# A change to a kernel

A Trainium2 kernel in Tile for eight cores. Each change is traced through the code before it is run; then its result is given, and at the end why.

## The inputs

From the reference program:

~~~python
D_MODEL = 1024
BATCH = 1
SEQ = 1024
DEPTH = 2
N_MIXERS = 2
RMS_EPS = 1e-6
SB_HEADS = 8
SB_HEAD_DIM = D_MODEL // SB_HEADS
SB_WIDTH = SB_HEADS * SB_HEAD_DIM
Q_BLOCK = 128
HG_HEAD_K = 128
HG_HEADS = D_MODEL // HG_HEAD_K
HG_HEAD_V = D_MODEL // HG_HEADS
HG_KEY_WIDTH = HG_HEADS * HG_HEAD_K
HG_VALUE_WIDTH = HG_HEADS * HG_HEAD_V
CHUNK = 64
kernel_name = "hybrid_stickbreaking_hgrn2_trunk"
_drawn_inputs = setup_float32
def setup_float32(seed: int = 0) -> dict:
    key = jax.random.key(0)
    ks = jax.random.split(key, 12)
    n_a = (DEPTH + 1) // 2
    n_b = DEPTH // 2
    def normal(k, shape, scale):
        return jax.random.normal(k, shape, jnp.float32) * scale
    return {
        "x": normal(ks[0], (BATCH, SEQ, D_MODEL), 1.0),
        "sb_norm": 1.0 + normal(ks[1], (n_a, D_MODEL), 0.02),
        "sb_w_in": normal(ks[2], (n_a, D_MODEL, 4 * SB_WIDTH), D_MODEL ** -0.5),
        "sb_q_gain": 1.0 + normal(ks[3], (n_a, SB_HEAD_DIM), 0.02),
        "sb_k_gain": 1.0 + normal(ks[4], (n_a, SB_HEAD_DIM), 0.02),
        "sb_w_out": normal(ks[5], (n_a, SB_WIDTH, D_MODEL), SB_WIDTH ** -0.5),
        "hg_norm": 1.0 + normal(ks[6], (n_b, D_MODEL), 0.02),
        "hg_w_in": normal(ks[7], (n_b, D_MODEL, 2 * HG_KEY_WIDTH + 2 * HG_VALUE_WIDTH), D_MODEL ** -0.5),
        "hg_o_gain": 1.0 + normal(ks[8], (n_b, HG_HEAD_V), 0.02),
        "hg_w_out": normal(ks[9], (n_b, HG_VALUE_WIDTH, D_MODEL), HG_VALUE_WIDTH ** -0.5),
        "hg_lb_logits": normal(ks[10], (DEPTH, HG_KEY_WIDTH), 0.1),
    }
def setup_float32(seed=0):
    import zlib
    import numpy as np
    out = dict(_drawn_inputs(seed))
    spreads = {}
    factors = {'sb_norm': 4.118,
     'sb_q_gain': 8.0,
     'sb_k_gain': 8.0,
     'hg_norm': 3.879,
     'hg_o_gain': 5.51,
     'hg_lb_logits': 8.0}
    for name, (base, spread) in spreads.items():
        noise = np.random.default_rng([zlib.crc32(name.encode()), seed]).standard_normal(out[name].shape)
        drawn = base * np.exp(spread * noise) if base else spread * noise
        out[name] = __import__('jax').numpy.asarray(drawn.astype(out[name].dtype))
    for name, factor in factors.items():
        out[name] = (out[name] * factor).astype(out[name].dtype)
    return out
def setup_inputs():
    return {k: jnp.asarray(v).astype(jnp.bfloat16) for k, v in setup_float32(0).items()}
~~~

## The kernel

This version passes the check below.

~~~python
import contextlib
import numpy as np
import ml_dtypes
import concourse.bass as bass
from concourse import mybir
BF = mybir.dt.bfloat16
F32 = mybir.dt.float32
F16 = mybir.dt.float16
U16 = mybir.dt.uint16
ALU = mybir.AluOpType
AF = mybir.ActivationFunctionType
NPBF = ml_dtypes.bfloat16
EPS = 1e-6
SEQ = 1024
LEVELS = (1, 2, 4, 8, 16, 32, 64)
PIECES = ((0, 2), (2, 2), (4, 2), (6, 1), (7, 1))
def input_shard_spec():
    eight = ("core_a", "core_b", "hbm")
    return {
        "sb_w_out": (None, None, eight),
        "hg_w_out": (None, None, eight),
        "hg_lb_logits": (None, eight),
    }
def level_masks():
    m = np.zeros((128, len(LEVELS), 64), np.float32)
    s = np.arange(128)
    for li, b in enumerate(LEVELS):
        odd = np.concatenate([np.arange(o, o + b) for o in range(b, 128, 2 * b)])
        m[:, li, :] = (s[:, None] // b + 1 == odd[None, :] // b) & ((s[:, None] // b) % 2 == 0)
    return m.reshape(128, -1)
def interleave(*streams):
    left = [[s, n, 0] for s, n in streams]
    while left:
        left.sort(key=lambda e: (e[2] + 0.5) / e[1])
        e = left[0]
        e[2] += 1
        try:
            next(e[0])
        except StopIteration:
            left.remove(e)
def kernel(tc, ins, outs):
    nc = tc.nc
    out = outs[0]
    pe, act, dve, pool, sp = nc.tensor, nc.scalar, nc.vector, nc.gpsimd, nc.sync
    with contextlib.ExitStack() as st:
        cst = st.enter_context(tc.sbuf_pool(name="cst", bufs=1))
        big = st.enter_context(tc.sbuf_pool(name="big", bufs=1))
        wk = st.enter_context(tc.sbuf_pool(name="wk", bufs=2))
        pZ = st.enter_context(tc.psum_pool(name="pZ", bufs=1))
        pT = st.enter_context(tc.psum_pool(name="pT", bufs=1))
        pO = st.enter_context(tc.psum_pool(name="pO", bufs=1))
        pX = st.enter_context(tc.psum_pool(name="pX", bufs=3))
        pY = st.enter_context(tc.psum_pool(name="pY", bufs=2))
        def const(name, arr, eng, dt):
            t = cst.tile(list(arr.shape), dt, name=name)
            eng.dma_start(out=t[:], in_=nc.inline_tensor(arr, name="tab_" + name)[:])
            return t
        pid = sp.partition_id()
        x = ins["x"][0]
        xt = [big.tile([128, 1024], BF, name="xt%d" % b, tag="xt%d" % (b % 6)) for b in range(8)]
        eye = np.eye(128, dtype=np.float32)
        IB = const("IB", eye.astype(NPBF), sp, BF)
        G = cst.tile([32, 128], BF, name="G")
        dve.memset(G[:], 0.0)
        act.dma_start(out=G[0:8, :], in_=ins["sb_norm"][0].rearrange("(k p) -> k p", p=128))
        act.dma_start(out=G[8:16, :], in_=ins["hg_norm"][0].rearrange("(k p) -> k p", p=128))
        act.dma_start(out=G[16:17, :], in_=ins["sb_q_gain"][:, :])
        act.dma_start(out=G[17:18, :], in_=ins["sb_k_gain"][:, :])
        act.dma_start(out=G[18:19, :], in_=ins["hg_o_gain"][:, :])
        act.dma_start(out=G[19:21, :], in_=ins["hg_lb_logits"][:, :])
        sp.dma_start(out=xt[0][:], in_=x[0:128, :])
        W1r = big.tile([128, 8, 4, 128], BF, name="W1r", tag="Wr")
        w1v = ins["sb_w_in"][0].rearrange("(k p) (j c) -> p k j c", p=128, j=4)
        for k in range(8):
            sp.dma_start(out=W1r[:, k], in_=w1v[:, k, :, bass.ds(pid * 128, 128)])
        for b in range(1, 8):
            sp.dma_start(out=xt[b][:], in_=x[b * 128:b * 128 + 128, :])
        neg = np.where(np.arange(128)[None, :] >= np.arange(128)[:, None], -1e30, 0.0)
        NEG = const("NEG", neg.astype(np.float32).astype(NPBF), sp, BF)
        xc = big.tile([128, 8, 128], BF, name="xc")
        sp.dma_start(out=xc[:], in_=x.rearrange("(b p) d -> p b d", p=128)[:, :, bass.ds(pid * 128, 128)])
        Wo1 = big.tile([128, 8, 128], BF, name="Wo1")
        sp.dma_start(out=Wo1[:], in_=ins["sb_w_out"][0].rearrange("(k p) c -> p k c", p=128))
        W2r = big.tile([128, 8, 4, 128], BF, name="W2r", tag="Wr")
        w2v = ins["hg_w_in"][0].rearrange("(k p) (j c) -> p k j c", p=128, j=4)
        for k in range(8):
            sp.dma_start(out=W2r[:, k], in_=w2v[:, k, :, bass.ds(pid * 128, 128)])
        LM = const("LM", level_masks().astype(NPBF), sp, BF)
        Wo2 = big.tile([128, 8, 128], BF, name="Wo2")
        sp.dma_start(out=Wo2[:], in_=ins["hg_w_out"][0].rearrange("(k p) c -> p k c", p=128))
        mh = cst.tile([128, 8], F32, name="mh")
        dve.memset(mh[:], -0.5)
        onesb = cst.tile([128, 1], BF, name="onesb")
        dve.memset(onesb[:], 1.0)
        ones32 = cst.tile([128, 128], F32, name="ones32")
        dve.memset(ones32[:], 1.0)
        oga = [big.tile([128, 8, n * 128], BF, name="oga%d" % p) for p, (_, n) in enumerate(PIECES)]
        u2a = [big.tile([128, 8, n * 130], U16, name="u2a%d" % p) for p, (_, n) in enumerate(PIECES)]
        o2a = [big.tile([128, 8, n * 128], BF, name="o2a%d" % p) for p, (_, n) in enumerate(PIECES)]
        oua = [big.tile([128, 8, n * 128], BF, name="oua%d" % p) for p, (_, n) in enumerate(PIECES)]
        msg = [big.tile([128, n * 130], U16, name="msg%d" % p) for p, (_, n) in enumerate(PIECES)]
        cc = st.enter_context(tc.collective(
            replica_groups=[list(range(8))], sems=4 * len(PIECES),
            shared_outs=[t[:] for t in oga + u2a + o2a + oua]))
        semq = list(cc.sems)
        def gather(dst, src):
            s = semq.pop(0)
            inc = cc.remote_dma_broadcast_einops(dst, src, remote_sem=s, repeat="R p f -> S p R f")
            cc.wait_inc(s, inc, acquire=[dst])
        def rstd(ss, n, cols, tag):
            m = wk.tile([128, cols], F32, name="rm" + tag)
            dve.tensor_scalar(m[:], ss, 1.0 / n, EPS, ALU.mult, ALU.add)
            r = wk.tile([128, cols], F32, name="rr" + tag)
            pool.tensor_tensor(r[:], m[:], mh[:, 0:cols], ALU.pow)
            return r
        I16 = cst.tile([128, 128], F16, name="I16")
        dve.tensor_copy(I16[:], IB[:])
        I32 = cst.tile([128, 128], F32, name="I32")
        act.copy(I32[:], IB[:])
        pgn = pT.tile([128, 32], BF, name="pgn", tag="T")
        pe.transpose(pgn[:], G[:], IB[0:32, 0:32])
        gf = cst.tile([128, 32], F32, name="gf")
        dve.tensor_copy(gf[:], pgn[:])
        ld = cst.tile([128, 2], F32, name="ld")
        dve.tensor_tensor(ld[:, 0:1], gf[:, 20:21], gf[:, 19:20], ALU.subtract)
        dve.tensor_tensor(ld[:, 1:2], gf[:, 19:20], gf[:, 20:21], ALU.subtract)
        lb = cst.tile([128, 2], F32, name="lb")
        act.activation(lb[:], ld[:], AF.Sigmoid)
        W1 = big.tile([128, 8, 512], F16, name="W1")
        W2 = big.tile([128, 8, 512], F16, name="W2")
        def scale_w(dst, src, g0):
            for k in range(8):
                dve.tensor_scalar(dst[:, k, :], src[:, k].rearrange("p j c -> p (j c)"),
                                  gf[:, g0 + k:g0 + k + 1], None, ALU.mult)
        xT = [big.tile([128, 8, 128], BF, name="xT%d" % b) for b in range(8)]
        rx = {}
        qT = big.tile([128, SEQ], F16, name="qT")
        kT = big.tile([128, SEQ], F16, name="kT")
        V = big.tile([128, 8, 128], BF, name="V")
        scale = 128.0 ** -0.5
        def prep(b):
            px = pX.tile([128, 8, 128], BF, name="px", tag="X")
            for k in range(8):
                pe.transpose(px[:, k, :], xt[b][:, k * 128:(k + 1) * 128], IB[:])
            dve.tensor_copy(xT[b][:, 0:4, :], px[:, 0:4, :])
            act.copy(xT[b][:, 4:8, :], px[:, 4:8, :])
            jx = wk.tile([128, 1024], BF, name="jx")
            ssx = wk.tile([128, 1], F32, name="ssx")
            act.activation(jx[:], xt[b][:], AF.Square, accum_out=ssx[:])
            m = wk.tile([128, 1], F32, name="rmx")
            dve.tensor_scalar(m[:], ssx[:], 1.0 / 1024, EPS, ALU.mult, ALU.add)
            rx[b] = big.tile([128, 1], F32, name="rx%d" % b)
            pool.tensor_tensor(rx[b][:], m[:], mh[:, 0:1], ALU.pow)
        silg = {}
        def proj1(b):
            pj = pX.tile([128, 512], F32, name="pj", tag="X")
            for k in range(8):
                pe.matmul(pj[:], lhsT=xT[b][:, k, :], rhs=W1[:, k, :], start=k == 0, stop=k == 7)
            yield
            r = rx[b]
            ssq = wk.tile([128, 2], F32, name="ssq")
            jk = wk.tile([128, 256], BF, name="jk")
            for i in range(2):
                act.activation(jk[:, i * 128:i * 128 + 128], pj[:, i * 128:i * 128 + 128], AF.Square,
                               scale=r[:], accum_out=ssq[:, i:i + 1])
            qk = wk.tile([128, 256], F16, name="qk")
            dve.tensor_scalar(qk[:], pj[:, 0:256], r[:], None, ALU.mult)
            sg = wk.tile([128, 128], F16, name="sg")
            act.activation(sg[:], pj[:, 384:512], AF.Sigmoid, scale=r[:])
            act.activation(V[:, b, :], pj[:, 256:384], AF.Copy, scale=r[:])
            rq = rstd(ssq[:], 128, 2, "q")
            yield
            silg[b] = big.tile([128, 128], F16, name="silg%d" % b)
            dve.scalar_tensor_tensor(silg[b][:], pj[:, 384:512], r[:], sg[:], ALU.mult, ALU.mult)
            dg = wk.tile([128, 2, 128], F16, name="dg")
            pt = pY.tile([128, 2, 128], F32, name="pt", tag="Y")
            for i in range(2):
                dve.tensor_scalar(dg[:, i, :], I16[:], rq[:, i:i + 1], None, ALU.mult)
                pe.matmul(pt[:, i, :], lhsT=qk[:, i * 128:i * 128 + 128], rhs=dg[:, i, :], start=True, stop=True)
            sl = slice(b * 128, b * 128 + 128)
            act.activation(qT[:, sl], pt[:, 0, :], AF.Copy, scale=gf[:, 16:17])
            dve.tensor_scalar(kT[:, sl], pt[:, 1, :], gf[:, 17:18], None, ALU.mult)
            yield
        def attend(b, og):
            L = (b + 1) * 128
            C = wk.tile([128, SEQ], F32, name="C")
            P = wk.tile([128, SEQ + 1], F32, name="P")
            w = wk.tile([128, SEQ], BF, name="w")
            wT = wk.tile([128, SEQ], BF, name="wT")
            dve.memset(P[:, L:L + 1], 1.0)
            parts = [(s, min(512, L - s)) for s in range(0, L, 512)][::-1]
            for s, n in parts:
                z = pZ.tile([128, 512], F32, name="z", tag="Z")
                last = s + n == L
                pe.matmul(z[:, 0:n], lhsT=qT[:, L - 128:L], rhs=kT[:, s:s + n], start=True, stop=not last)
                if last:
                    pe.matmul(z[:, n - 128:n], lhsT=IB[:], rhs=NEG[:], start=False, stop=True)
                act.activation(C[:, s:s + n], z[:, 0:n], AF.Sigmoid, scale=-scale)
                cr = C[:, s:s + n][:, ::-1]
                dve.tensor_tensor_scan(P[:, s:s + n][:, ::-1], cr, cr, 1.0 if last else P[:, s + n:s + n + 1],
                                       ALU.mult, ALU.bypass)
                pool.tensor_tensor(w[:, s:s + n], P[:, s + 1:s + n + 1], P[:, s:s + n], ALU.subtract)
                yield
            po = pO.tile([128, 128], F32, name="po", tag="O")
            first = True
            for s, n in parts:
                pw = pT.tile([128, 512], BF, name="pw", tag="T")
                for i in range(0, n, 128):
                    pe.transpose(pw[:, i:i + 128], w[:, s + i:s + i + 128], IB[:])
                act.copy(wT[:, s:s + n], pw[:, 0:n])
                for i in range(0, n, 128):
                    blk = (s + i) // 128
                    pe.matmul(po[:], lhsT=wT[:, s + i:s + i + 128], rhs=V[:, blk, :],
                              start=first, stop=(s == 0 and i == n - 128))
                    first = False
                yield
            ot = wk.tile([128, 128], BF, name="ot")
            dve.tensor_tensor(ot[:], po[:], silg[b][:], ALU.mult)
            pgt = pT.tile([128, 128], BF, name="pgt", tag="T")
            pe.transpose(pgt[:], ot[:], IB[:])
            act.copy(og, pgt[:])
            yield
        def attention(p):
            b0, nb = PIECES[p]
            og = big.tile([128, nb * 128], BF, name="og%d" % p)
            for b in range(b0, b0 + nb):
                yield from attend(b, og[:, (b - b0) * 128:(b - b0) * 128 + 128])
            gather(oga[p][:], og[:])
            yield
        S = [big.tile([128, 128], F32, name="S%d" % i) for i in range(2)]
        S16 = [big.tile([128, 128], F16, name="SH%d" % i) for i in range(2)]
        def layer2(p):
            b0, NB = PIECES[p]
            PT = NB * 128
            ph = pX.tile([128, PT], F32, name="ph", tag="X")
            for r in range(8):
                pe.matmul(ph[:], lhsT=Wo1[:, r, :], rhs=oga[p][:, r, :], start=r == 0, stop=False)
            for i in range(NB):
                pe.matmul(ph[:, i * 128:i * 128 + 128], lhsT=xc[:, b0 + i, :], rhs=IB[:],
                          start=False, stop=i == NB - 1)
            h = msg[p][:, 0:PT].bitcast(F16)
            sqh = wk.tile([128, PT], BF, name="sqh")
            act.activation(sqh[:], ph[:], AF.Square)
            dve.tensor_copy(h, ph[:])
            yield
            pss = pY.tile([128, NB], F32, name="pss", tag="Y")
            for i in range(NB):
                pe.matmul(pss[:, i:i + 1], lhsT=sqh[:, i * 128:i * 128 + 128], rhs=onesb[:], start=True, stop=True)
            act.copy(msg[p][:, PT:].bitcast(F32), pss[:])
            gather(u2a[p][:], msg[p][:])
            yield
            ua = u2a[p][:, :, 0:PT].bitcast(F16)
            sr = wk.tile([128, NB], F32, name="sr")
            dve.tensor_reduce(sr[:], u2a[p][:, :, PT:].bitcast(F32).rearrange("p r b -> p b r"),
                              mybir.AxisListType.X, ALU.add)
            rh = rstd(sr[:], 1024, NB, "h")
            pf = pX.tile([128, 2, PT], F32, name="pf", tag="X")
            pq = pX.tile([128, 2, PT], F32, name="pq", tag="X")
            def project(dst, j):
                for k in range(8):
                    pe.matmul(dst, lhsT=W2[:, k, j * 128:j * 128 + 128], rhs=ua[:, k, :],
                              start=k == 0, stop=k == 7)
            project(pf[:, 0, :], 1)
            rd = wk.tile([128, NB, 128], F32, name="rd")
            prb = pY.tile([128, PT], F32, name="prb", tag="Y")
            for i in range(NB):
                dve.tensor_scalar(rd[:, i, :], I32[:], rh[:, i:i + 1], None, ALU.mult)
            pe.matmul(prb[:], lhsT=ones32[:], rhs=rd[:].rearrange("p b t -> p (b t)"), start=True, stop=True)
            rb = wk.tile([128, PT], F32, name="rb")
            act.copy(rb[:], prb[:])
            yield
            tf = wk.tile([128, PT], F32, name="tf")
            dve.tensor_tensor(tf[:], pf[:, 0, :], rb[:], ALU.mult)
            sf = wk.tile([128, PT], F32, name="sf")
            act.activation(sf[:], tf[:], AF.Sigmoid)
            project(pq[:, 0, :], 0)
            project(pq[:, 1, :], 3)
            yield
            T = [wk.tile([128, PT >> l], F32, name="T%d" % l) for l in range(8)]
            dve.tensor_scalar(T[0][:], sf[:], lb[:, 1:2], lb[:, 0:1], ALU.mult, ALU.add)
            QK = wk.tile([128, 2, PT], F16, name="QK")
            dve.tensor_scalar(QK[:, 1, :], T[0][:], -1.0, 1.0, ALU.mult, ALU.add)
            for l in range(7):
                tv = T[l][:].rearrange("p (n c) -> p n c", c=2)
                pool.tensor_tensor(T[l + 1][:], tv[:, :, 0], tv[:, :, 1], ALU.mult)
            tq = wk.tile([128, 2, PT], F16, name="tq")
            dve.tensor_tensor(tq[:], pq[:], rb[:].unsqueeze(1).broadcast_to([128, 2, PT]), ALU.mult)
            sq2 = wk.tile([128, 2, PT], F16, name="sq2")
            act.activation(sq2[:], tq[:], AF.Sigmoid)
            qg = wk.tile([128, 2, PT], F16, name="qg")
            dve.tensor_tensor(qg[:], tq[:], sq2[:], ALU.mult)
            q0 = qg[:, 0, :]
            dve.tensor_tensor(QK[:, 0, :], q0, T[0][:], ALU.mult)
            yield
            for i in range(NB):
                for k in range(8):
                    pe.matmul(pf[:, 1, i * 128:i * 128 + 128], lhsT=ua[:, k, i * 128:i * 128 + 128],
                              rhs=W2[:, k, 256:384], start=k == 0, stop=k == 7)
            iv = wk.tile([128, PT], F16, name="iv")
            for i in range(NB):
                act.activation(iv[:, i * 128:i * 128 + 128], pf[:, 1, i * 128:i * 128 + 128], AF.Copy,
                               scale=rh[:, i:i + 1])
            yield
            ps = [pX.tile([128, 7, 64], F32, name="ps", tag="X") for _ in range(NB)]
            pd = pY.tile([128, NB, 128], F32, name="pd", tag="Y")
            for c in range(NB):
                sl = slice(c * 128, c * 128 + 128)
                pe.matmul(pd[:, c, :], lhsT=QK[:, 1, sl], rhs=q0[:, sl], start=True, stop=True)
            SD = wk.tile([128, NB, 128], BF, name="SD")
            for l, b in enumerate(LEVELS):
                for c in range(NB):
                    sl = slice(c * 128, c * 128 + 128)
                    qv = QK[:, 0, sl].rearrange("p (n c b) -> p n c b", c=2, b=b)
                    pe.matmul(ps[c][:, l, :], lhsT=QK[:, 1, sl], rhs=qv[:, :, 1, :], start=True, stop=True)
                n = PT // (2 * b)
                tv = T[l][:].rearrange("p (n c) -> p n c", c=2)
                for e in range(2):
                    v = QK[:, e, :].rearrange("p (n c b) -> p n c b", c=2, b=b)[:, :, 1 - e, :]
                    dve.tensor_tensor(v, v, tv[:, :, e].unsqueeze(2).broadcast_to([128, n, b]), ALU.mult)
                if l == 0:
                    dve.tensor_tensor(SD[:], pd[:], IB[:].unsqueeze(1).broadcast_to([128, NB, 128]), ALU.mult)
                yield
            po = pY.tile([128, PT], F32, name="po2", tag="Y")
            for c in range(NB):
                g = b0 + c
                sl = slice(c * 128, c * 128 + 128)
                SM = wk.tile([128, 7, 64], BF, name="SM")
                dve.tensor_tensor(SM[:], ps[c][:], LM[:].rearrange("p (l t) -> p l t", l=7), ALU.mult)
                pe.matmul(po[:, sl], lhsT=iv[:, sl], rhs=SD[:, c, :], start=True, stop=False)
                for l, b in enumerate(LEVELS):
                    ov = po[:, sl].rearrange("p (n c b) -> p n c b", c=2, b=b)[:, :, 1, :]
                    pe.matmul(ov, lhsT=iv[:, sl], rhs=SM[:, l, :], start=False, stop=(l == 6 and g == 0))
                if g:
                    pe.matmul(po[:, sl], lhsT=S16[g % 2][:], rhs=QK[:, 0, sl], start=False, stop=True)
                yield
                if g < 7:
                    pk = pX.tile([128, 128], F16, name="pk", tag="X")
                    pe.transpose(pk[:], QK[:, 1, sl], I16[:])
                    KT = wk.tile([128, 128], F16, name="KT")
                    act.copy(KT[:], pk[:])
                    pU = pX.tile([128, 128], F32, name="pU", tag="X")
                    pe.matmul(pU[:], lhsT=KT[:], rhs=iv[:, sl], start=True, stop=True)
                    Sn = S[(g + 1) % 2]
                    if g:
                        dve.scalar_tensor_tensor(Sn[:], S[g % 2][:], T[7][:, c:c + 1], pU[:], ALU.mult, ALU.add)
                    else:
                        dve.tensor_copy(Sn[:], pU[:])
                    act.copy(S16[(g + 1) % 2][:], Sn[:])
                    yield
            sq = wk.tile([128, PT], BF, name="sq")
            act.activation(sq[:], po[:], AF.Square)
            og2 = wk.tile([128, PT], F32, name="og2")
            dve.tensor_tensor(og2[:], po[:], qg[:, 1, :], ALU.mult)
            pn = pY.tile([128, NB], F32, name="pn", tag="Y")
            for i in range(NB):
                pe.matmul(pn[:, i:i + 1], lhsT=sq[:, i * 128:i * 128 + 128], rhs=onesb[:], start=True, stop=True)
            ro = rstd(pn[:], 128, NB, "o")
            yield
            dr = wk.tile([128, NB, 128], F32, name="dr")
            for i in range(NB):
                dve.tensor_scalar(dr[:, i, :], I32[:], ro[:, i:i + 1], None, ALU.mult)
            pr = pY.tile([128, PT], F32, name="pr", tag="Y")
            pe.matmul(pr[:], lhsT=ones32[:], rhs=dr[:].rearrange("p b t -> p (b t)"), start=True, stop=True)
            o2g = big.tile([128, PT], BF, name="o2g%d" % p)
            dve.scalar_tensor_tensor(o2g[:], og2[:], gf[:, 18:19], pr[:], ALU.mult, ALU.mult)
            gather(o2a[p][:], o2g[:])
            yield
            pz = pX.tile([128, NB, 128], F32, name="pz", tag="X")
            for i in range(NB):
                sl = slice(i * 128, i * 128 + 128)
                for rr in range(8):
                    pe.matmul(pz[:, i, :], lhsT=o2a[p][:, rr, sl], rhs=Wo2[:, rr, :], start=rr == 0, stop=False)
                pe.matmul(pz[:, i, :], lhsT=h[:, sl], rhs=I16[:], start=False, stop=True)
            ob = big.tile([128, PT], BF, name="ob%d" % p)
            act.copy(ob[:], pz[:].rearrange("p b t -> p (b t)"))
            gather(oua[p][:], ob[:])
            for i in range(NB):
                g = b0 + i
                sp.dma_start(out=out[0, g * 128:g * 128 + 128, :].rearrange("p (r c) -> p r c", c=128),
                             in_=oua[p][:, :, i * 128:i * 128 + 128])
            yield
        def load(lo, hi):
            for b in range(lo, hi):
                prep(b)
                if b == 0:
                    scale_w(W1, W1r, 0)
                yield from proj1(b)
        def run(g):
            for _ in g:
                pass
        run(load(0, 2))
        interleave((load(2, 4), 6), (attention(0), 7))
        run(load(4, 8))
        scale_w(W2, W2r, 8)
        n = len(PIECES)
        for p in range(n):
            streams = [(layer2(p), 26)]
            if p + 1 < n:
                streams.append((attention(p + 1), 14 if p + 1 < 3 else 7))
            interleave(*streams)
~~~

## The check

Each version is built for the chip and then run in the instruction-level simulator with its race detector on. The run must end, and the outputs must be finite and agree with the reference within bounds. A version can fail by a data race, a semaphore race, a deadlock, NaN or inf, wrong values, a read of memory that it has not written, or a refusal by the build. The simulator fills memory that was never written with NaN and refuses most reads of bytes that still belong to an earlier tile. Tile gives a tile its slot at its first write; tiles of one tag take their slots in the order in which the code first writes them, while other ready work may be reordered; a deadlock over slots is found when the kernel is built.

## Change 1, to the kernel above

~~~diff
--- before.py
+++ after.py
@@ -28,16 +28,24 @@
         odd = np.concatenate([np.arange(o, o + b) for o in range(b, 128, 2 * b)])
         m[:, li, :] = (s[:, None] // b + 1 == odd[None, :] // b) & ((s[:, None] // b) % 2 == 0)
     return m.reshape(128, -1)
-def interleave(*streams):
-    left = [[s, n, 0] for s, n in streams]
-    while left:
-        left.sort(key=lambda e: (e[2] + 0.5) / e[1])
-        e = left[0]
-        e[2] += 1
+def weave(streams):
+    begun, done, live = {}, {}, []
+    waiting = dict(streams)
+    while waiting or live:
+        for name in list(waiting):
+            gen, start = waiting[name]
+            t = start(done, begun)
+            if t is not None:
+                begun[name] = t
+                live.append([t, name, gen])
+                del waiting[name]
+        live.sort(key=lambda e: e[0])
+        e = live[0]
         try:
-            next(e[0])
+            e[0] += next(e[2])
         except StopIteration:
-            left.remove(e)
+            done[e[1]] = e[0]
+            live.remove(e)
 def kernel(tc, ins, outs):
     nc = tc.nc
     out = outs[0]
@@ -156,7 +164,7 @@
             pj = pX.tile([128, 512], F32, name="pj", tag="X")
             for k in range(8):
                 pe.matmul(pj[:], lhsT=xT[b][:, k, :], rhs=W1[:, k, :], start=k == 0, stop=k == 7)
-            yield
+            yield 0.9
             r = rx[b]
             ssq = wk.tile([128, 2], F32, name="ssq")
             jk = wk.tile([128, 256], BF, name="jk")
@@ -169,7 +177,7 @@
             act.activation(sg[:], pj[:, 384:512], AF.Sigmoid, scale=r[:])
             act.activation(V[:, b, :], pj[:, 256:384], AF.Copy, scale=r[:])
             rq = rstd(ssq[:], 128, 2, "q")
-            yield
+            yield 0.7
             silg[b] = big.tile([128, 128], F16, name="silg%d" % b)
             dve.scalar_tensor_tensor(silg[b][:], pj[:, 384:512], r[:], sg[:], ALU.mult, ALU.mult)
             dg = wk.tile([128, 2, 128], F16, name="dg")
@@ -180,7 +188,7 @@
             sl = slice(b * 128, b * 128 + 128)
             act.activation(qT[:, sl], pt[:, 0, :], AF.Copy, scale=gf[:, 16:17])
             dve.tensor_scalar(kT[:, sl], pt[:, 1, :], gf[:, 17:18], None, ALU.mult)
-            yield
+            yield 0.4
         def attend(b, og):
             L = (b + 1) * 128
             C = wk.tile([128, SEQ], F32, name="C")
@@ -200,7 +208,7 @@
                 dve.tensor_tensor_scan(P[:, s:s + n][:, ::-1], cr, cr, 1.0 if last else P[:, s + n:s + n + 1],
                                        ALU.mult, ALU.bypass)
                 pool.tensor_tensor(w[:, s:s + n], P[:, s + 1:s + n + 1], P[:, s:s + n], ALU.subtract)
-                yield
+                yield 0.8
             po = pO.tile([128, 128], F32, name="po", tag="O")
             first = True
             for s, n in parts:
@@ -213,20 +221,22 @@
                     pe.matmul(po[:], lhsT=wT[:, s + i:s + i + 128], rhs=V[:, blk, :],
                               start=first, stop=(s == 0 and i == n - 128))
                     first = False
-                yield
+                yield 0.8
             ot = wk.tile([128, 128], BF, name="ot")
             dve.tensor_tensor(ot[:], po[:], silg[b][:], ALU.mult)
             pgt = pT.tile([128, 128], BF, name="pgt", tag="T")
             pe.transpose(pgt[:], ot[:], IB[:])
             act.copy(og, pgt[:])
-            yield
+            yield 0.8
         def attention(p):
             b0, nb = PIECES[p]
             og = big.tile([128, nb * 128], BF, name="og%d" % p)
             for b in range(b0, b0 + nb):
+                while b not in loaded:
+                    yield 0.3
                 yield from attend(b, og[:, (b - b0) * 128:(b - b0) * 128 + 128])
             gather(oga[p][:], og[:])
-            yield
+            yield 0.1
         S = [big.tile([128, 128], F32, name="S%d" % i) for i in range(2)]
         S16 = [big.tile([128, 128], F16, name="SH%d" % i) for i in range(2)]
         def layer2(p):
@@ -242,13 +252,13 @@
             sqh = wk.tile([128, PT], BF, name="sqh")
             act.activation(sqh[:], ph[:], AF.Square)
             dve.tensor_copy(h, ph[:])
-            yield
+            yield 1.2
             pss = pY.tile([128, NB], F32, name="pss", tag="Y")
             for i in range(NB):
                 pe.matmul(pss[:, i:i + 1], lhsT=sqh[:, i * 128:i * 128 + 128], rhs=onesb[:], start=True, stop=True)
             act.copy(msg[p][:, PT:].bitcast(F32), pss[:])
             gather(u2a[p][:], msg[p][:])
-            yield
+            yield 3.0
             ua = u2a[p][:, :, 0:PT].bitcast(F16)
             sr = wk.tile([128, NB], F32, name="sr")
             dve.tensor_reduce(sr[:], u2a[p][:, :, PT:].bitcast(F32).rearrange("p r b -> p b r"),
@@ -268,14 +278,14 @@
             pe.matmul(prb[:], lhsT=ones32[:], rhs=rd[:].rearrange("p b t -> p (b t)"), start=True, stop=True)
             rb = wk.tile([128, PT], F32, name="rb")
             act.copy(rb[:], prb[:])
-            yield
+            yield 1.5
             tf = wk.tile([128, PT], F32, name="tf")
             dve.tensor_tensor(tf[:], pf[:, 0, :], rb[:], ALU.mult)
             sf = wk.tile([128, PT], F32, name="sf")
             act.activation(sf[:], tf[:], AF.Sigmoid)
             project(pq[:, 0, :], 0)
             project(pq[:, 1, :], 3)
-            yield
+            yield 1.0
             T = [wk.tile([128, PT >> l], F32, name="T%d" % l) for l in range(8)]
             dve.tensor_scalar(T[0][:], sf[:], lb[:, 1:2], lb[:, 0:1], ALU.mult, ALU.add)
             QK = wk.tile([128, 2, PT], F16, name="QK")
@@ -291,7 +301,7 @@
             dve.tensor_tensor(qg[:], tq[:], sq2[:], ALU.mult)
             q0 = qg[:, 0, :]
             dve.tensor_tensor(QK[:, 0, :], q0, T[0][:], ALU.mult)
-            yield
+            yield 1.5
             for i in range(NB):
                 for k in range(8):
                     pe.matmul(pf[:, 1, i * 128:i * 128 + 128], lhsT=ua[:, k, i * 128:i * 128 + 128],
@@ -300,7 +310,7 @@
             for i in range(NB):
                 act.activation(iv[:, i * 128:i * 128 + 128], pf[:, 1, i * 128:i * 128 + 128], AF.Copy,
                                scale=rh[:, i:i + 1])
-            yield
+            yield 1.0
             ps = [pX.tile([128, 7, 64], F32, name="ps", tag="X") for _ in range(NB)]
             pd = pY.tile([128, NB, 128], F32, name="pd", tag="Y")
             for c in range(NB):
@@ -319,10 +329,12 @@
                     dve.tensor_tensor(v, v, tv[:, :, e].unsqueeze(2).broadcast_to([128, n, b]), ALU.mult)
                 if l == 0:
                     dve.tensor_tensor(SD[:], pd[:], IB[:].unsqueeze(1).broadcast_to([128, NB, 128]), ALU.mult)
-                yield
+                yield 0.75
             po = pY.tile([128, PT], F32, name="po2", tag="Y")
             for c in range(NB):
                 g = b0 + c
+                while len(stated) < g:
+                    yield 0.2
                 sl = slice(c * 128, c * 128 + 128)
                 SM = wk.tile([128, 7, 64], BF, name="SM")
                 dve.tensor_tensor(SM[:], ps[c][:], LM[:].rearrange("p (l t) -> p l t", l=7), ALU.mult)
@@ -332,7 +344,7 @@
                     pe.matmul(ov, lhsT=iv[:, sl], rhs=SM[:, l, :], start=False, stop=(l == 6 and g == 0))
                 if g:
                     pe.matmul(po[:, sl], lhsT=S16[g % 2][:], rhs=QK[:, 0, sl], start=False, stop=True)
-                yield
+                yield 0.9
                 if g < 7:
                     pk = pX.tile([128, 128], F16, name="pk", tag="X")
                     pe.transpose(pk[:], QK[:, 1, sl], I16[:])
@@ -346,7 +358,8 @@
                     else:
                         dve.tensor_copy(Sn[:], pU[:])
                     act.copy(S16[(g + 1) % 2][:], Sn[:])
-                    yield
+                    stated.append(g)
+                    yield 0.9
             sq = wk.tile([128, PT], BF, name="sq")
             act.activation(sq[:], po[:], AF.Square)
             og2 = wk.tile([128, PT], F32, name="og2")
@@ -355,7 +368,7 @@
             for i in range(NB):
                 pe.matmul(pn[:, i:i + 1], lhsT=sq[:, i * 128:i * 128 + 128], rhs=onesb[:], start=True, stop=True)
             ro = rstd(pn[:], 128, NB, "o")
-            yield
+            yield 2.0
             dr = wk.tile([128, NB, 128], F32, name="dr")
             for i in range(NB):
                 dve.tensor_scalar(dr[:, i, :], I32[:], ro[:, i:i + 1], None, ALU.mult)
@@ -364,7 +377,7 @@
             o2g = big.tile([128, PT], BF, name="o2g%d" % p)
             dve.scalar_tensor_tensor(o2g[:], og2[:], gf[:, 18:19], pr[:], ALU.mult, ALU.mult)
             gather(o2a[p][:], o2g[:])
-            yield
+            yield 2.5
             pz = pX.tile([128, NB, 128], F32, name="pz", tag="X")
             for i in range(NB):
                 sl = slice(i * 128, i * 128 + 128)
@@ -378,23 +391,28 @@
                 g = b0 + i
                 sp.dma_start(out=out[0, g * 128:g * 128 + 128, :].rearrange("p (r c) -> p r c", c=128),
                              in_=oua[p][:, :, i * 128:i * 128 + 128])
-            yield
-        def load(lo, hi):
-            for b in range(lo, hi):
+            yield 1.0
+        def load():
+            for b in range(8):
                 prep(b)
                 if b == 0:
                     scale_w(W1, W1r, 0)
                 yield from proj1(b)
-        def run(g):
-            for _ in g:
-                pass
-        run(load(0, 2))
-        interleave((load(2, 4), 6), (attention(0), 7))
-        run(load(4, 8))
-        scale_w(W2, W2r, 8)
+                loaded.append(b)
+                if b == 4:
+                    scale_w(W2, W2r, 8)
+        loaded, stated = [], []
         n = len(PIECES)
+        streams = {"load": (load(), lambda done, begun: 0.0)}
         for p in range(n):
-            streams = [(layer2(p), 26)]
-            if p + 1 < n:
-                streams.append((attention(p + 1), 14 if p + 1 < 3 else 7))
-            interleave(*streams)
+            def begin_a(done, begun, p=p):
+                if p == 0:
+                    return 4.2
+                return done.get("a%d" % (p - 1))
+            def begin_l(done, begun, p=p):
+                if "a%d" % p not in done or (p and "l%d" % (p - 1) not in begun):
+                    return None
+                return max(done["a%d" % p] + 2.0, begun["l%d" % (p - 1)] + 8.0 if p else 0.0)
+            streams["a%d" % p] = (attention(p), begin_a)
+            streams["l%d" % p] = (layer2(p), begin_l)
+        weave(streams)
~~~

### Trace

1. Hunks in order.
   - `interleave` becomes `weave`, a virtual-clock scheduler over named generators. It touches no buffer.
   - `proj1`, `attend` and `layer2` yield numbers instead of None.
   - `attention` gains `while b not in loaded: yield 0.3`.
   - `layer2` gains `while len(stated) < g: yield 0.2` and `stated.append(g)`.
   - `load` now covers all eight blocks, and `scale_w(W2, W2r, 8)` moves behind block 4.
   - The driver registers load, a0..a4 and l0..l4 with start rules. Emission order therefore changes for pool tags X (3 slots) and Y (2). No tile, shape or semaphore count changes.

2. Does the Python itself run? `loaded, stated = [], []` is assigned in `kernel` before `weave(streams)` resumes any generator, so both closures are bound. `p=p` binds the loop value. Every `yield` reached by `weave` carries a number, `yield from` included. `live` cannot be empty: load starts at 0.0, a0 at 4.2, each a(p) starts in the pass after a(p-1) ends, and a4's end leaves l-streams to start. No fault.

3. Emission times by hand.
   - load: block b projects at 2b, with later segments at 2b+0.9 and 2b+1.6; `loaded.append(b)` runs at 2b+2.0. W2 is scaled at 10.
   - a0: 4.2, 5.0, 5.8, 6.6, 7.4, 8.2, gather 9.0, done 9.1.
   - a1: 9.1, gather 13.9, done 14.0. a2: blocks 4 and 5 have two parts each, five segments, gather 22.0, done 22.1. a3: gather 26.1. a4: gather 30.2.
   - l starts: l0 max(11.1, 0)=11.1; l1 max(16.0, 19.1)=19.1; l2 max(24.1, 27.1)=27.1; l3 35.1; l4 43.1.

4. Is anything read before its writer in the code? Block 4 is needed at 14.0 and is appended at 10; block 5 is needed at 18.0 and appended at 12. `silg[b]`, `qT`, `kT` and `V` thus precede each use. l0 reads `W2` at 15.3, after 10. `oga[p]` is gathered at 9.0, 13.9, 22.0, 26.1 and 30.2, and first read at 11.1, 19.1, 27.1, 35.1 and 43.1. Each read follows its writer, so the dependency tracking sees true RAW edges.

5. The recurrent state now crosses overlapping layers. l0's segments: pf 15.3, pq 16.8, T 17.8, iv 19.3, levels 20.3 to 24.8, c0 25.55, state 26.45, c1 27.35, state 28.25, pn 29.15, pr 31.15, pz 33.65. l1's c0 comes at 33.55 with g=2 and `stated` = [0, 1], so the guard passes. l2's c0 is 41.55, after l1's last state at 36.25. l3 (g=6) is at 49.55, after 44.25. l4 (g=7) is at 57.55, after 50.45. `S16[g % 2]` is read for g before its slot is rewritten for g+2, in code order. The state chain holds.

6. Tag X: can the three slots form a cycle? The order from l0 on is pf0, pq0, ph1, ps0a, ps0b, pf1, pq1, pk0a, pU0a, ph2, pk0b, pU0b, ps1a, ps1b, pf2, pq2, pz0, pk1a, and so on. At pq1 the slots hold ps0a, ps0b and pf1, while `dve.tensor_tensor(SM[:], ps[c][:], ...)` for c=0 is emitted later (25.55 against 24.8). That read needs only the level matmuls, `LM` and an SM slot; none depends on pq1. Other ready work may be reordered, so ps0a comes free for pq1.

7. Next, pk0a wants a slot with ps0b, pf1 and pq1 live. SM for c=1 needs no pk0a: only ps0b and the second SM slot. In addition, pq1 ends at `tq` and pf1 at `iv`, and neither needs a later X tile. pU0a follows once `KT` has copied pk0a. ph2 ends at `sqh` and `h`. The same shape recurs at pq2: SM1a needs SM0a's slot, released by the po2 matmuls of l0, all earlier.

8. pz0 (33.65) sits between pq2 and pk1a, with ps1b, pf2 and pq2 live after SM1a. It takes ps1b's slot through SM1b, whose slot comes from SM0b, read by l0's po2. Its first write waits on the o2 gather of l0, fed by pr0, pn0, po2 and the state from pU0b, all earlier in X. The middle trip, pq3 (40.8), pz1 (41.65), pk2a (42.45), repeats it: SM2a and SM2b need SM1a and SM1b, released by po2 of l1, whose S16 comes from pU0b and pU1a. In the last trip l3 and l4 have one ps each, which is looser.

9. Tag Y with two slots: pd0 and pss1 (a tie at 20.3), prb1 23.3, po2 of l0 25.55, pss2 and pd1 (a tie at 28.3), pn0 29.15, pr0 31.15, prb2 31.3, po2 of l1 33.55, pss3 and pd2 36.3, pn1, pr1, prb3, po2 of l2 41.55. Are two po2 ever held at once? po2 of l0 ends at `sq`/`og2` (29.15), before po2 of l1. While one is held, each other Y tile ends by one read: pss by the copy to `msg`, pd by `SD`, prb by `rb`. Either outcome of the float ties gives the same result.

10. Could X and Y close a cycle together? pf1's release needs `rb`, hence prb1, hence pd0 and pss1, which rest on ph1 and l0's QK. pss2 needs ph2, after pU0a in X; po2 of l0 also needs pU0a, and pU0a's matmul reads only `iv` and `KT`, the copy of pk0a. prb2 needs pr0 first, which needs po2 of l0 complete, which needs pU0a, pk0a and SM0b. Every edge points backward in emission. The graph stays acyclic.

11. The `wk` tags with two buffers: could a third live layer starve? T, QK and qg of l2 are first written at 33.8; l0's last uses are T7 at 28.25, QK 28.25 and qg 29.15. l3 writes at 41.8 against l1's 37.15; l4 at 49.8 against 45.15. `iv` of l2 (35.3) follows l0's 28.25, and SD of l2 (36.3) follows 27.35. `rh` and `rb` follow likewise. The release always precedes in code.

12. Attention tags Z, T, O: only one a(p) is live, since a(p) starts at the end of a(p-1). pgn is earlier. The weave inserts no other user of these tags.

13. Semaphores: five gathers in attention plus fifteen in layer2 make 20 pops of `sems=4 * len(PIECES)` = 20. Pop order is fixed at build and common to all cores, one semaphore per gather, so no wait can be met by another's increment. Which queue holds `cc.wait_inc` is not printed. With the same order on all cores, a wait follows its own send, so a cross-core cycle is not visible.

14. PSUM collisions: banks total 1+1+1+3+2 = 8 and each tile owns a bank. The Trainium skill says engines must be kept apart by bank and quadrant; bank-level dependencies inside a tile are unchanged, as no accumulation group was split or reordered inside its stream. Two layers never share a live tile, so a `start=True` clears only its own bank.

15. Weighing: the riskiest new access is the first write of pq1 with ps0a, ps0b and pf1 holding tag X. The `SM` product, which needs no later tile, closes it. Numerics are untouched. Residual risk is a slot deadlock found at build. The forecast is a pass.

Verdict before the run: it passes the check (chance of passing: 82 in 100).

### Result

The version passed the check.

## Why change 1 passed

A near version read memory that it had not written, or went out of bounds:

~~~text
concourse.bass_interp.WorkerFailure: Worker process crashed during simulation: 6 (exit code 1), 8 (exit code 1)
Worker 6 raised RuntimeError: Attempt to read data for sbuf tensor W2_222 (id: 57) accessed memory that's uninitialized
(The other workers' errors are in this exception's `raised`, and on stderr.)
~~~

From that version to this one:

~~~diff
--- before.py
+++ after.py
@@ -233,4 +233,6 @@
             og = big.tile([128, nb * 128], BF, name="og%d" % p)
             for b in range(b0, b0 + nb):
+                while b not in loaded:
+                    yield 0.3
                 yield from attend(b, og[:, (b - b0) * 128:(b - b0) * 128 + 128])
             gather(oga[p][:], og[:])
@@ -332,4 +334,6 @@
             for c in range(NB):
                 g = b0 + c
+                while len(stated) < g:
+                    yield 0.2
                 sl = slice(c * 128, c * 128 + 128)
                 SM = wk.tile([128, 7, 64], BF, name="SM")
@@ -355,4 +359,5 @@
                         dve.tensor_copy(Sn[:], pU[:])
                     act.copy(S16[(g + 1) % 2][:], Sn[:])
+                    stated.append(g)
                     yield 0.9
             sq = wk.tile([128, PT], BF, name="sq")
@@ -395,7 +400,7 @@
                 yield from proj1(b)
                 loaded.append(b)
-            scale_w(W2, W2r, 8)
-            yield 0.5
-        loaded = []
+                if b == 4:
+                    scale_w(W2, W2r, 8)
+        loaded, stated = [], []
         n = len(PIECES)
         streams = {"load": (load(), lambda done, begun: 0.0)}
~~~

The easiest break was `W2` being read before it is written. `layer2(0)` is emitted from 11.1 on the virtual clock (a0 ends at 9.1, plus 2.0). After `yield 1.2` and `yield 3.0` it reaches `project(pf[:, 0, :], 1)` at 15.3, the first code that reads `W2`.

In this version `if b == 4: scale_w(W2, W2r, 8)` is emitted when block 4 ends, at 5 × 2.0 = 10.0. The writer therefore precedes the reader in code, and Tile can order the pair.

The near version called `scale_w(W2, W2r, 8)` after all eight blocks, at 16.0, which is 0.7 after the read. Its message names `W2_222` as uninitialized, which fits. Tracking by access history has no earlier write to attach such a read to. In the base kernel, sequential `run(load(4, 8))` and then `scale_w` stood before any `layer2`.

The other added lines do not spin at these numbers: blocks 2 to 5 are loaded at 6, 8, 10 and 12 and needed at 9.1, 11.5, 14.0 and 18.0, and each `g` finds its state appended.

The slots also hold: `pq1`, at 24.8, can take `ps0a`'s slot because the `SM` product needs no later X tile. The deciding rule, writer before reader in emission order, rests on the code and the message.

On a chip. No chip run of this version is shown, and a pass in the simulator leaves that open.

The trace in hindsight. Step 4 decided it: "l0 reads `W2` at 15.3, after 10".

Step 6, "The order from l0 on is pf0, pq0, ph1": false. l0's first X tile is `ph` at 11.1, and load's `px` and `pj` for blocks 6 and 7 (12.0 and 14.0) precede pf0.

Step 8, "the state from pU0b": false. `layer2(0)` at g=1 reads `S16[1]`, made from pU0a; pU0b feeds l1. The same sentence's "all earlier in X" is also false: pr0, pn0 and po2 carry tag Y.

Step 10, "Every edge points backward in emission": false. pq1 at 24.8 waits on the `SM` product at 25.55, as step 6 itself says.

Step 13 left open which queue holds `cc.wait_inc`; by default it executes nothing and holds no engine. The pass settles the slot doubt for this build. The remaining times and the 20 semaphores recount correctly.

To carry over. When phases run one after another are replaced by generators woven on a virtual clock, compute the emission time of every shared buffer's writer and of its first reader, since code order decides which write a read is tied to.
